# A change to a kernel

A Trainium2 kernel in raw Bass. Each change is traced through the code before it is run; then its result is given, and at the end why.

## The inputs

From the reference program:

~~~python
D_MODEL = 1024
BATCH = 1
SEQ = 256
DEPTH = 1
MIX_WIDTH = D_MODEL
MLA_WIDTH = MIX_WIDTH // 2
RET_WIDTH = MIX_WIDTH - MLA_WIDTH
MLA_HEADS = 4
MLA_NOPE_DIM = 128
MLA_ROPE_DIM = 64
MLA_QK_DIM = MLA_NOPE_DIM + MLA_ROPE_DIM
MLA_V_DIM = MLA_WIDTH // MLA_HEADS
MLA_Q_RANK = 256
MLA_KV_RANK = 128
Q_BLOCK = 128
RET_HEADS = 4
RET_HEAD_DIM = RET_WIDTH // RET_HEADS
RET_CHUNK = 128
MEM_TOKENS = 256
CROSS_HEADS = 4
CROSS_HEAD_DIM = D_MODEL // CROSS_HEADS
N_GROUPS = 4
EXPERTS_PER_GROUP = 8
N_EXPERTS = N_GROUPS * EXPERTS_PER_GROUP
TOP_K = 2
EXPERT_FF = 256
ROPE_BASE = 10000.0
EPS = 1e-6
NEG_INF = -1e30
IN_SPLITS = (MLA_Q_RANK, MLA_KV_RANK, MLA_ROPE_DIM, RET_WIDTH, RET_WIDTH, RET_WIDTH, RET_WIDTH)
IN_COLS = sum(IN_SPLITS)
DEPTH_2 = 2
HEAD_DIM = 64
FOX_HEADS = 8
FOX_WIDTH = FOX_HEADS * HEAD_DIM
POOL_GROUPS = 4
POOL_WINDOWS = (2, 4, 8, 16)
POOL_WIDTH = D_MODEL - FOX_WIDTH
POOL_GROUP_DIM = POOL_WIDTH // POOL_GROUPS
RWKV_HEADS = D_MODEL // HEAD_DIM
def setup_inputs(seed=0):
    out = dict(first_inputs(seed))
    for name, value in second_inputs(seed + 1).items():
        if name != "x":
            out[name + "_2"] = value
    return out
def setup_inputs(seed=0):
    import zlib
    import numpy as np
    out = dict(_drawn_inputs(seed))
    spreads = {}
    factors = {'mla_q_norm_g': 7.082,
     'mla_kv_norm_g': 8.0,
     'mla_q_qk_g': 8.0,
     'mla_k_qk_g': 8.0,
     'ret_gn_g': 13.815,
     'cross_norm_g': 8.0,
     'mem_norm_g': 4.01,
     'cross_q_qk_g': 4.271,
     'cross_k_qk_g': 4.673,
     'hy_f_bias_2': 21.808,
     'hy_q_gain_2': 118.944,
     'hy_k_gain_2': 123.4,
     'rw_k_k_2': 200.0,
     'rw_ln_b_2': 200.0,
     'moe_norm_g': 8.0,
     'router_b_group': 8.0,
     'router_b_expert': 8.0,
     'ffn_norm_2': 3.246,
     'hy_pool_scale_2': 33.063,
     'rw_w0_2': 3.654,
     'rw_w1_2': 8.0,
     'rw_w2_2': 8.0,
     'rw_a0_2': 2.776,
     'rw_a1_2': 3.354,
     'rw_a2_2': 3.321,
     'rw_k_a_2': 20.662,
     'rw_r_k_2': 2.979,
     'rw_ln_w_2': 44.842}
    for name, (base, spread) in spreads.items():
        noise = np.random.default_rng([zlib.crc32(name.encode()), seed]).standard_normal(out[name].shape)
        drawn = base * np.exp(spread * noise) if base else spread * noise
        out[name] = __import__('jax').numpy.asarray(drawn.astype(out[name].dtype))
    for name, factor in factors.items():
        out[name] = (out[name] * factor).astype(out[name].dtype)
    return out
~~~

## The kernel

This version passes the check below. Parts that the changes do not touch are left out, as marked.

~~~python
import itertools
from contextlib import ExitStack
import numpy as np
import concourse.bass as bass
from concourse import mybir
F32 = mybir.dt.float32
R32 = mybir.dt.float32r
I32 = mybir.dt.int32
ALU = mybir.AluOpType
ACT = mybir.ActivationFunctionType
AX = mybir.AxisListType
P = 128
S = 256
T = S // P
D = 1024
KD = D // P
# ... lines 17 to 20 left out
QK = ND + RD
IN1 = QR + KVR + RD + 4 * RW
G, EPG, FF = 4, 8, 256
FH, HD, FW = 8, 64, 512
# ... lines 25 to 27 left out
RH = D // HD
GN_EPS = 64e-5
CH = 64
GL, DL = 160, 64
CONST = {}
def _constants():
    i = np.arange(P)
    parts = {}
    parts["ident"] = np.eye(P)
    causal = np.where(i[None, :] <= i[:, None], 0.0, NEG)
    parts["cmask"] = np.concatenate([causal, np.zeros((P, P)), causal], 1)
    half = 64
    parts["invf"] = np.repeat((10000.0 ** (-np.arange(half, dtype=np.float64) / half))[None], P, 0)
    lg = np.log(1.0 - 2.0 ** (-5.0 - np.arange(H)))
    dec = np.zeros((P, H, 3, P))
    for h in range(H):
        d = i[None, :] - i[:, None]
        diag = np.where(d >= 0, np.exp(np.maximum(d, 0) * lg[h]), 0.0)
        dec[:, h, 0] = diag
        dec[:, h, 1] = np.exp((d + P) * lg[h])
        dec[:, h, 2] = diag
    parts["decay"] = (dec * P ** -0.5).reshape(P, -1)
    pool = np.zeros((P, 4, 3, P))
    j = np.arange(S)
    for g, w in enumerate(POOLS):
        m = np.where((j[:, None] <= j[None, :]) & (j[:, None] > j[None, :] - w), 1.0, 0.0)
        m = m / np.minimum(j + 1, w)[None, :] - np.eye(S)
# ... lines 55 to 57 left out
    parts["pool"] = pool.reshape(P, -1)
    sel = np.zeros((P, FH, P))
    for h in range(FH):
        sel[h, h] = 1.0
    parts["sel"] = sel.reshape(P, -1)
    parts["tri"] = (i[:, None] <= i[None, :]).astype(float)
    parts["ones"] = np.ones((P, P))
    blk = i // CH
    same = blk[:, None] == blk[None, :]
    strict = same & (i[:, None] < i[None, :])
    incl = same & (i[:, None] <= i[None, :])
# ... lines 69 to 75 stand in the diff
    parts["rwcum"] = c * (incl - half_to_mid)
    parts["rwcumx"] = c * (strict - half_to_mid)
    parts["rwends"] = np.concatenate([(c * (incl - half_to_mid))[:, CH - 1::CH], (c * half_to_mid)[:, CH - 1::CH]], 1)
    parts["eye2"] = np.concatenate([np.eye(CH)] * 2, 0)
    lv = []
    b = 1
    ic = np.arange(CH)
    while b < CH:
# ... lines 84 to 86 left out
    eye = np.eye(CH)
    parts["rwlev"] = np.concatenate([np.concatenate([eye - m for m in lv[1:]], 1)] * 2, 0)
    parts["rwlevT"] = np.concatenate([eye - lv[0].T] * 2, 0)
    parts["strictP"] = (i[:, None] < i[None, :]).astype(float)
    parts["iota"] = np.repeat(np.arange(P)[None], P, 0)
    parts["gidx"] = np.repeat(np.arange(8)[None], P, 0)
    out, at = [], 0
    for k, v in parts.items():
        CONST[k] = (at, at + v.shape[1])
        at += v.shape[1]
        out.append(v.astype(np.float32))
    return np.ascontiguousarray(np.concatenate(out, 1))
# ... lines 99 to 108 left out
def build(nc, out, phases="ABCDEFGO", **A):
    ctx = ExitStack()
    with ctx:
# ... lines 112 to 124 left out
        def sem(name):
            if name not in sems:
                sems[name] = ctx.enter_context(nc.semaphore(name))
            return sems[name]
# ... lines 129 to 137 left out
        full = {r: sem(f"full_{r}") for r in RINGS}
        moved = {r: sem(f"moved_{r}") for r in RINGS}
# ... lines 140 to 144 left out
        def fill(pe, ring, name):
            n, size = filled[ring], len(RINGS[ring])
            filled[ring] += 1
            jobs[name] = (ring, n)
            if n >= size:
                pe.wait_ge(moved[ring], moves(ring, n - size + 1))
            return RINGS[ring][n % size]
        def take(eng, ring, name):
            n = taken[ring]
            assert jobs[name] == (ring, n), (name, jobs[name], ring, n)
            taken[ring] += 1
            eng.wait_ge(full[ring], n + 1)
            return RINGS[ring][n % len(RINGS[ring])]
        def peek(eng, name):
            ring, n = jobs[name]
            eng.wait_ge(full[ring], n + 1)
            return RINGS[ring][n % len(RINGS[ring])]
        def await_moved(eng, *names):
            need = {}
            for name in names:
                ring, n = jobs[name]
                need[ring] = max(need.get(ring, 0), n + 1)
            for ring, n in need.items():
                eng.wait_ge(moved[ring], moves(ring, n))
# ... lines 169 to 172 left out
        SLOT, SLOTS, MORE = 2048, 8, 9
        WORK = 26496
        arena = sb_both("arena", SLOTS * SLOT + WORK)
        ring_w, work = arena[:, 0:SLOTS * SLOT], arena[:, SLOTS * SLOT:]
        rounded_at["ring_w"], rounded_at["work"] = rounded_at["arena"], rounded_at["arena"] + 4 * SLOTS * SLOT
# ... lines 178 to 185 left out
        def slot_view(slots, parts, kt, cols, as_rounded=False):
            if slots[0] < SLOTS:
                name, base, at = "ring_w", ring_w, slots[0] * SLOT
            elif slots[0] < 13:
                name, base, at = "work", work, EXTRA + (slots[0] - SLOTS) * SLOT
            elif slots[0] < 15:
                name, base, at = "work", work, 6144 + (slots[0] - 13) * SLOT
# ... lines 193 to 196 left out
            return base[0:parts, at:at + kt * cols].rearrange("p (k n) -> p k n", k=kt)
# ... lines 198 to 206 left out
        def unit(name, src, kt, cols, parts=P, slot=None, pieces=None):
            s = next_slot[0] if slot is None else slot
            next_slot[0] = (s + 1) % SLOTS
            views[name] = (s,), parts, kt, cols
# ... lines 211 to 222 left out
        def stream(sp, names):
            for name in names:
# ... lines 225 to 232 left out
                if name.startswith("w_ro."):
                    await_moved(sp, "Z1.0.1")
# ... lines 235 to 334 left out
        def norm_act(act, u, src, xn=xn, sq=sq, dst_stat=0, ready=None, by_row=False):
            for t in range(T):
# ... lines 337 to 341 left out
                to, x_ = xn[:, t], src[:, t]
                if by_row:
                    to, x_ = to.rearrange("q (k p) -> q p k", k=KD), x_.rearrange("q (p k) -> q p k", k=KD)
# ... lines 345 to 354 left out
        def norm_pe(pe, u, xn=xn, tiles=range(T), ring="D"):
# ... lines 356 to 367 left out
        def norm_half_dve(dve, u, gain, t, half, hT=hT, gi=0, gains=None):
# ... lines 369 to 378 left out
        def norm_linear(pe, u, name, n_cols, rings, first=True, between=None):
# ... lines 380 to 400 left out
        def part_high_act(act, name, n):
# ... lines 402 to 406 left out
            nc.scalar.copy(part_high(name, n), unit_view(f"{name}.{c}.{k0}")).then_inc(sem("w_high"), 1)
# ... lines 408 to 415 left out
        def norm_split_dve(dve, u, gain, t, gi=0, halves=range(2)):
            tok = slice(t * P, (t + 1) * P)
# ... lines 418 to 424 left out
        def rounded_linear(pe, u, name, rings, order, ahead_of={}):
            rest = range(2, parts_of(name)[-1][0] + 1)
            for c, t in order + [(c, t) for c in rest for t in range(T)]:
# ... lines 428 to 431 left out
                tok = slice(t * P, (t + 1) * P)
# ... lines 433 to 453 left out
        def row_dma(eng, name, r):
            src = A[name]
            axes = "abc"[:len(src.shape)]
            flat = src.rearrange(" ".join(axes) + " -> (" + " ".join(axes) + ")") if len(axes) > 1 else src
            eng.dma_start(rows_in[COL[name]:COL[name] + r, :], flat.rearrange("(r c) -> r c", c=P)).then_inc(sem("rows_in"), 16)
# ... lines 459 to 490 left out
            nc.tensor.transpose(ps[:, 0:NROWS], rows_in[0:NROWS, :], ident[0:NROWS, 0:NROWS]).then_inc(full["D"], 1)
        def start_dve(dve):
            ps = take(dve, "D", "cols")
            nc.vector.tensor_copy(cols[:, 0:NROWS], ps[:, 0:NROWS]).then_inc(moved["D"], 1)
# ... lines 495 to 521 left out
        def rope(eng, ve, link, x, n, half, t, scratch, step, done=None):
# ... lines 523 to 684 left out
        def mixA_act(act):
# ... lines 686 to 716 left out
            for c, w_ in ((0, 512), (1, 256)):
                ps = take(act, "A", f"uq.{c}.0")
                nc.scalar.copy(qk[:, 0, 0].rearrange("p h d -> p (h d)")[:, c * 512:c * 512 + w_], ps[:, 0:w_]).then_inc(moved["A"], 1)
            for c in range(2):
# ... lines 721 to 723 left out
                nc.scalar.copy(val[:, 0, 2 * c:2 * c + 2], v[:, :, ND:]).then_inc(moved["A"], 1)
# ... lines 725 to 731 left out
            for j in range(2):
                for kind, dst, n in (("nopeT", nopeT, P), ("ropeT", ropeT, RD)):
                    ps = take(act, "A", f"{kind}.{j}.0")
                    nc.scalar.copy(dst[0:n, j, 0:2], ps[0:n, :].rearrange("p (a b) -> p a b", a=2)).then_inc(moved["A"], 1)
# ... lines 736 to 767 left out
        def mixA_dve(dve):
# ... lines 769 to 798 left out
                nc.vector.tensor_copy(qk[:, 1, 0].rearrange("p h d -> p (h d)")[:, c * 512:c * 512 + w_], ps[:, 0:w_]).then_inc(moved["D"], 1)
# ... lines 800 to 803 left out
                nc.vector.tensor_copy(val[:, 1, 2 * c:2 * c + 2], v[:, :, ND:]).then_inc(moved["D"], 1)
# ... lines 805 to 807 left out
            for t in range(T):
                q_ = qk[:, t].rearrange("p j h d -> p (j h) d")
                s_ = scr[:, 0:8 * QK].rearrange("p (a b) -> p a b", a=8)
# ... lines 811 to 836 left out
                    nc.vector.tensor_copy(dst[0:n, j, 2:4], ps[0:n, :].rearrange("p (a b) -> p a b", a=2)).then_inc(moved["D"], 1)
# ... lines 838 to 858 left out
                nc.vector.tensor_copy(ro[:, t].rearrange("p h d -> p (h d)"), ps[:, :]).then_inc(moved["D"], 1)
# ... lines 860 to 1064 left out
        def stepT_act(act, u, i, down_done, o="", per=1):
# ... lines 1066 to 1068 left out
            nc.scalar.copy(actT[:, i % 2].rearrange("p a b -> p (a b)"), ps[:, 0:FF]).then_inc(moved["TT" + o], 1)
# ... lines 1070 to 1285 left out
        def moe_y_act(act, q):
# ... lines 1287 to 1290 left out
            for c in range(2):
                act.wait_ge(sem("down_moe"), 2 * q + c + 1)
                nc.scalar.copy(ysb[:, c * 512:(c + 1) * 512], RINGS["Y"][0][c][:, :]).then_inc(moved["Y"], 1)
# ... lines 1294 to 1322 left out
        def moe_dve(dve):
# ... lines 1324 to 1338 left out
                V.tensor_copy(logit[:, t], ps[:, 0:36]).then_inc(moved["D"], 1)
# ... lines 1340 to 1349 left out
            mine, other = bc(bias8, EPG, 3), bc(bias8, EPG, 2)
# ... lines 1351 to 1380 left out
            V.tensor_copy(place_of, by_tile).then_inc(moved["D"], 1)
            ps = take(dve, "D", "count")
            V.tensor_copy(count, ps[:, 0:NE]).then_inc(moved["D"], 1)
# ... lines 1384 to 1480 left out
        def add_swiglu(ph, u, layer, after, fenced, gu_slots=GU_SLOTS, d_slots=D_SLOTS):
# ... lines 1482 to 1497 left out
            def cut(dve, piece_no):
# ... lines 1499 to 1514 left out
                s_ = slice(piece * k, (piece + 1) * k)
                split(h[:, s_], low_slot(j)[:, s_], low_slot(j, False)[:, s_], sem(f"cut_{u}"))
            def gu3_pe(pe, i, middle):
# ... lines 1518 to 1520 left out
                tok = slice(t * P, (t + 1) * P)
# ... lines 1522 to 1601 left out
            def input_dve(dve, t):
                for half in range(2):
                    ring = "DN"[t]
                    ps = take(dve, ring, f"hT_{u}.{t}.{half}")
                    h4, tok = slice(half * 4, half * 4 + 4), slice(t * P, (t + 1) * P)
# ... lines 1607 to 1610 left out
                    split(hTh[:, h4, tok], hTl[:, h4, tok], hT[:, h4, tok], sem(f"input_cut_{u}"))
# ... lines 1612 to 1730 left out
        def fox_act(act):
# ... lines 1732 to 1757 left out
            for p in range(FH // 2):
                act.wait_ge(sem("fnmax"), p + 1)
                for h in (2 * p, 2 * p + 1):
                    for t, (lo, hi) in enumerate(((0, P), (P, 3 * P))):
# ... lines 1762 to 1784 left out
        def fox_dve(dve):
# ... lines 1786 to 1811 left out
            def turned_qk():
                dve.wait_ge(sem("zeros"), 4)
                dve.wait_ge(sem("gains_in"), 80)
                for t in range(T):
                    for j in range(2):
                        ps = take(dve, "D", f"fT.{j}.{t}")
                        v = ps[:, :].rearrange("p (k n) -> p k n", k=4)
                        s_ = slice(t * P, (t + 1) * P)
                        if j == 0:
                            V.tensor_scalar(fqz[0:HD, 0::2, s_], v[0:HD], cols[0:HD, P:P + 1], None, ALU.mult)
                            V.tensor_scalar(fqz[HD:, 1::2, s_], v[HD:], cols[HD:, P:P + 1], None, ALU.mult).then_inc(moved["D"], 1)
                        else:
                            V.tensor_scalar(fkT[:, :, s_], v, cols[:, P + 1:P + 2], None, ALU.mult).then_inc(moved["D"], 1)
# ... lines 1825 to 1840 left out
            V.tensor_scalar(ncumT[0:FH], ps[0:FH, P:3 * P], -1.0, None, ALU.mult).then_inc(moved["D"], 1)
# ... lines 1842 to 1847 left out
            def pair_scores_dve(p):
                pair = slice(2 * p, 2 * p + 2)
                for h in (2 * p, 2 * p + 1):
                    ps = take(dve, "D", f"fscore.{h}")
                    for t, (lo, hi) in enumerate(((0, P), (P, 3 * P))):
# ... lines 1853 to 1856 left out
                L(V.tensor_reduce(fst[:, 4, pair], fsc[:, pair, 0:P], AX.X, ALU.max, negate=True))
                V.tensor_reduce(fst[:, 5, pair], fsc[:, pair, P:], AX.X, ALU.max, negate=True).then_inc(sem("fnmax"), 1)
            def pair_probs_dve(p):
                pair = slice(2 * p, 2 * p + 2)
                dve.wait_ge(sem("fexp"), 4 * p + 4)
                L(V.reciprocal(fst[:, 6:8, pair], fst[:, 6:8, pair]))
                for t, (lo, hi) in enumerate(((0, P), (P, 3 * P))):
                    V.tensor_tensor(fsc[:, pair, lo:hi], fsc[:, pair, lo:hi], bc(fst[:, 6 + t, pair], hi - lo, 2),
# ... lines 1865 to 1867 left out
                V.tensor_tensor(mixT[:, p, :], ps[:, 0:S], gateT[:, p, :], ALU.mult).then_inc(moved["D"], 1)
# ... lines 1869 to 1887 left out
        k_ = view(10240, T, D)
        v_ = view(12288, T, D)
        a_ = view(14336, T, D)
        s_ = view(16384, T, D)
# ... lines 1892 to 1902 left out
        R0 = ring_w[:, 0:4 * SLOT]
        RB = ring_w[:, 4 * SLOT:8 * SLOT]
        AR = [R0[:, 0:2048].rearrange("p (q j n) -> p q j n", q=8, j=2), view(0, 8, 2, P)]
        BK = [R0[:, 2048:4096].rearrange("p (q j n) -> p q j n", q=8, j=2), view(2048, 8, 2, P)]
        NM = [R0[:, 4096:8192].rearrange("p (h n) -> p h n", h=RH), view(4096, RH, 256)]
        MV = [R0[:, 2048:3072].rearrange("p (h n) -> p h n", h=RH), view(2048, RH, HD)]
# ... lines 1909 to 1915 stand in the diff
        in_ring = lambda at: at
        in_work = lambda at: SLOTS * SLOT + at
        MV_AT = (in_ring(2048), in_work(2048))
        NM_AT = (in_ring(4096), in_work(4096))
        RT_AT = in_ring(4 * SLOT)
        YI_AT = tuple(in_ring(4 * SLOT + 1024 * (1 + t)) for t in range(T))
        def two_blocks(w, first, second):
            one = arena[w, first:first + HD]
            return bass.AP(tensor=one.tensor, offset=one.offset, ap=[one.ap[0], [second - first, 2], [1, HD]])
        HALVES = (slice(0, CH), slice(CH, P))
# ... lines 1926 to 1930 left out
        NP_ = RH // 2
        if "F" in phases:
            FWORK = work[:, 20480:23552]
            lw1, la1 = (FWORK[:, o:o + KD * DL].rearrange("p (k n) -> p k n", k=KD) for o in (0, 512))
            lw2, la2 = FWORK[:, 1024:2048], FWORK[:, 2048:3072]
            def key_units(name, w):
                for i, (c, k0) in enumerate(((0, 0), (0, 4), (1, 0), (1, 4))):
# ... lines 1938 to 1945 left out
            key_units("w_rv", dram2("rw_w_v_2"))
# ... lines 1947 to 1950 left out
            for i, (c, k0) in enumerate(((0, 0), (0, 4), (1, 0), (1, 4))):
# ... lines 1952 to 1955 left out
        KEYS = ("w_rk", "w_rr", "w_rv")
# ... lines 1957 to 1959 left out
        x_high = {"w_rk": view_r(18432, KD, S), "w_rr": rounded4("const", pool_at), "w_rv": view_r(18432, KD, S)}
        x_low = {"w_rk": view_r(6144, KD, S), "w_rr": view_r(4096, KD, S), "w_rv": view_r(6144, KD, S)}
# ... lines 1962 to 1964 left out
        def w_count(name, c, k0):
            return COUNT_FROM["w_rk"] + 4 * KEYS.index(name) + QUARTERS.index((c, k0)) + 1
        def high_act(act, name, c, k0):
            _, _, slots, value = units[unit_at[f"{name}.{c}.{k0}"]]
            act.wait_ge(arrived[slots[0]], value)
            if name == "w_rk":
                act.wait_ge(sem("down_f0"), 16 + 2 * QUARTERS.index((c, k0)))
            nc.scalar.copy(w_high(name, c, k0), unit_view(f"{name}.{c}.{k0}")).then_inc(sem("w_high"), 1)
# ... lines 1973 to 1977 left out
        def key_linear(pe, name, rings, x_ready, second=None):
            order = [(0, 0), (1, 0), (0, 1), (1, 1)] if second is not None else [(0, 0), (0, 1), (1, 0), (1, 1)]
            for c, t in order:
                if second is not None and (c, t) == (1, 0):
                    second()
                tok = slice(t * P, (t + 1) * P)
                ps = fill(pe, rings[t], f"{name}.{c}.{t}")
                for k in range(KD):
# ... lines 1986 to 1991 left out
                    mm = three_passes(ps[:, :], (x_high[name][:, k, tok], x_low[name][:, k, tok]),
# ... lines 1993 to 1997 left out
        def rwkv_pe(pe):
# ... lines 1999 to 2018 left out
            for i, (name, lowT) in enumerate((("lw", wlow), ("la", alow)), 1):
# ... lines 2020 to 2032 left out
            def cumulative(t):
                for c in range(2):
                    for which in ("rwcum", "rwcumx"):
                        ps = fill(pe, "A", f"{which}.{c}.{t}")
                        nc.tensor.matmul(ps[:, :], C(which), s_[:, t, c * 512:(c + 1) * 512],
# ... lines 2038 to 2040 left out
            for t in range(T):
                for q in range(NP_):
                    o = (q * T + t) * 4
                    sq_ = s_[:, t, q * P:(q + 1) * P]
                    mm = nc.tensor.matmul(ps[:, o:o + 4], sq_, C("rwends"), start=True, stop=True)
            mm.then_inc(full["D"], 1)
            key_linear(pe, "w_rv", "AA", lambda t, half: pe.wait_ge(sem("x_low"), COUNT_FROM["f"] + 6))
# ... lines 2048 to 2054 left out
                                 start=True, stop=False)
            for t, c, ps in gates:
                nc.tensor.matmul(ps[:, :], glow[0:GL - P, 1, t * P:(t + 1) * P],
                                 w2[0:GL - P, 1, c * 512:(c + 1) * 512], start=False, stop=True).then_inc(full["A"], 1)
            turn_pe(pe, 0)
            products_pe(pe, 0)
# ... lines 2061 to 2066 stand in the diff
            inverse_start_pe(pe, 1)
# ... lines 2068 to 2073 stand in the diff
            turn_output_pe(pe, 0)
            scan_pe(pe, 3)
            def outputs(t):
                if t:
                    turn_output_pe(pe, t)
                await_moved(pe, f"ryT.{t}.1")
# ... lines 2080 to 2084 left out
        def turn_pe(pe, t):
            pe.wait_ge(sem("hats"), t + 1)
            for g in range(4):
                for kind, (x0, x1) in (("AR", (s_, r_)), ("BK", (a_, k_))):
                    ps = fill(pe, "A", f"{kind}.{t}.{g}")
                    for q in range(2):
                        o = (2 * g + q) * P
                        for j, src in enumerate((x0, x1)):
                            mm = nc.tensor.transpose(ps[:, (2 * q + j) * P:(2 * q + j + 1) * P], src[:, t, o:o + P], ident)
                    mm.then_inc(full["A"], 1)
        def products_pe(pe, t):
            for g in range(4):
                await_moved(pe, f"BK.{t}.{g}")
                pair = [fill(pe, "D", f"NM.{t}.{g}.{par}") for par in range(2)]
                for q in range(2):
# ... lines 2100 to 2109 stand in the diff
            ps = fill(pe, ring, f"{name}.{t}.{half}")
            for h in range(8):
                for w in HALVES:
                    mm = nc.tensor.matmul(ps[w, h * HD:(h + 1) * HD], lhs(w, 8 * half + h), rhs(w, 8 * half + h),
                                          start=True, stop=True)
            mm.then_inc(full[ring], 1)
# ... lines 2116 to 2125 stand in the diff
                for r, rows in enumerate(HALVES):
                    for x, cols_ in enumerate(HALVES):
                        h = 8 * half + 2 * j + x
                        mm = nc.tensor.matmul(out(pair[r], cols_, j), lhs(rows, h), rhs(rows, h), start=True, stop=True)
                        if j == 3 and x:
                            mm.then_inc(full[ring], 1)
        def level_pe(pe, t, lv):
            E = EL[lv % 2]
            one_block = lambda ps, c, j: ps[c, j * HD:(j + 1) * HD]
            for half in range(2):
                if lv == 0:
                    await_moved(pe, f"X2.{t}.{half}")
                    blocks_pe(pe, "D", "Q0", t, half, lambda w, h: NM[t][w, h, 0:CH], lambda w, h: E[w, h])
                    blocks_pe(pe, "A", "RY0", t, half, lambda w, h: E[w, h], lambda w, h: NM[t][w, h, 0:CH])
# ... lines 2140 to 2143 left out
                if lv == LEVELS - 1:
                    blocks_pe(pe, "A", f"RY{lv}", t, half, lambda w, h: E[w, h], lambda w, h: Yi[t][w, h])
                    continue
                crossed_pe(pe, "D", f"Q{lv}.{t}", half, lambda r, h: RT[r, h], lambda r, h: E[r, h], one_block)
                if lv < LEVELS - 2:
                    crossed_pe(pe, "A", f"RY{lv}.{t}", half, lambda r, h: E[r, h],
                               lambda r, h: two_blocks(r, RT_AT + h * HD, YI_AT[t] + h * HD),
# ... lines 2151 to 2153 left out
        def chunks_pe(pe, t):
            tok = lambda x, w, h: x[w, t, h * HD:(h + 1) * HD]
            for half in range(2):
                await_moved(pe, f"RY{LEVELS - 1}.{t}.{half}", f"Mv.{t}.{half}")
                for g in (2 * half, 2 * half + 1):
                    ps = fill(pe, "A", f"UG.{t}.{g}")
                    for i in range(4):
                        h = 4 * g + i
                        for w in HALVES:
                            mm = nc.tensor.matmul(ps[w, i * P:(i + 1) * P].rearrange("p (b n) -> p b n", b=2), Yi[t][w, h],
                                                  two_blocks(w, MV_AT[t] + h * HD, in_work(16384 + t * D + h * HD)),
                                                  start=True, stop=True)
# ... lines 2166 to 2203 stand in the diff
            t, c = ch // 2, ch % 2
            await_moved(pe, f"Z1.{t}.1")
            pe.wait_ge(sem("state"), ch)
            w = HALVES[c]
            pair = [fill(pe, "D", f"yS.{ch}.{par}") for par in range(2)]
            for q in range(NP_):
                for par, p in enumerate(HALVES):
                    mm = nc.tensor.matmul(pair[par][w, q * HD:(q + 1) * HD], HT[p, q, w], SS[p, ch % 2, q],
# ... lines 2212 to 2214 left out
            if ch < 3:
                pair = [fill(pe, "D", f"S.{ch}.{par}") for par in range(2)]
                for q in range(NP_):
                    for par, p in enumerate(HALVES):
                        mm = nc.tensor.matmul(pair[par][p, q * HD:(q + 1) * HD], WZ[p, c, q, 0:HD], SS[p, ch % 2, q],
# ... lines 2220 to 2222 left out
        def rwkv_act(act):
            norm_act(act, "f", X, ready=lambda t: await_moved(act, "y_f0") if t else act.wait_ge(sem("added_f0"), 1))
            def x_high_act(name, x, count, tok=slice(0, S), half=slice(0, KD)):
                act.wait_ge(sem("xi"), count)
                nc.scalar.copy(x_high[name][:, half, tok], x[:, half, tok]).then_inc(sem("x_high"), 1)
            for t in range(T):
                for half in range(2):
                    x_high_act("w_rk", xi[0], 2 * t + half + 1, slice(t * P, (t + 1) * P), slice(4 * half, 4 * half + 4))
# ... lines 2231 to 2233 left out
            for c in range(2):
                copy_chunk_act(act, f"w_rk.{c}.0", k_[:, 0, c * 512:(c + 1) * 512])
            for name, lowT, fn in (("lw", wlow, ACT.Tanh), ("la", alow, ACT.Copy)):
# ... lines 2237 to 2240 left out
                for c in range(2):
                    for t in range(T):
                        ps = take(act, "A", f"{name}.{c}.{t}")
                        dst = s_ if name == "lw" else a_
# ... lines 2245 to 2250 left out
            x_high_act("w_rv", xi[0], 8)
            high_act(act, "w_rv", 0, 0)
            high_act(act, "w_rv", 0, 4)
            copy_chunk_act(act, "w_rr.1.0", r_[:, 0, 512:1024])
            act.wait_ge(sem("xi"), 9)
            for t in range(T):
                if t:
                    act.wait_ge(sem("hats"), t)
                for c in range(2):
                    w = slice(c * 512, (c + 1) * 512)
# ... lines 2261 to 2265 left out
                if t == 0:
                    high_act(act, "w_rv", 1, 0)
                    high_act(act, "w_rv", 1, 4)
                    for c in range(2):
                        for t_ in range(T):
                            copy_chunk_act(act, f"w_rv.{c}.{t_}", v_[:, t_, c * 512:(c + 1) * 512])
            act.wait_ge(sem("fsum"), 1)
            nc.scalar.activation(fch, fch, ACT.Exp).then_inc(sem("fch"), 1)
            ps = take(act, "A", "glow")
            nc.scalar.activation(glow[:, 0], ps[:, 0:S], ACT.Sigmoid)
            nc.scalar.activation(glow[0:GL - P, 1], ps[0:GL - P, S:], ACT.Sigmoid).then_inc(moved["A"], 1)
            for t in range(T):
                if t:
# ... lines 2279 to 2293 stand in the diff
        def turn_act(act, t):
            for g in range(4):
# ... lines 2296 to 2306 stand in the diff
                    ps = take(act, "A", f"RY{lv}.{t}.{half}")
                    to = Yi[t] if lv else RT
                    nc.scalar.copy(flat(to[:, 8 * half:8 * half + 8]), ps[:, :]).then_inc(moved["A"], 1)
                    continue
                peek(act, f"RY{lv}.{t}.{half}.1")
                for r in range(2):
                    ps = take(act, "A", f"RY{lv}.{t}.{half}.{r}")
                    if lv < LEVELS - 2:
                        nc.scalar.copy(turned_blocks(half, r, YI_AT[t]),
                                       ps[:, :].rearrange("p (b j n) -> p b j n", b=2, j=4)).then_inc(moved["A"], 1)
                    else:
                        nc.scalar.copy(Yi[t][:, 8 * half + r:8 * half + 8:2],
                                       ps[:, 0:256].rearrange("p (j n) -> p j n", j=4)).then_inc(moved["A"], 1)
# ... lines 2320 to 2326 stand in the diff
        def rwkv_pool(pool):
            norm_pool(pool, "f")
            L = links["pool"]
            pool.wait_ge(sem("rstd_f"), T)
            nc.gpsimd.memset(wlow[HD:HD + 1], 1.0).then_inc(sem("low_ones"), 1)
# ... lines 2332 to 2346 left out
        def rwkv_rows(sp):
            for i, name in enumerate(("rw_k_k_2", "rw_k_a_2", "rw_r_k_2", "rw_ln_w_2", "rw_ln_b_2")):
                src = A[name] if name != "rw_r_k_2" else A[name].rearrange("a h d -> a (h d)")
                sp.dma_start(rows5[:, i], src.to_broadcast([P, D])).then_inc(sem("rows5_in"), 16)
        def rwkv_dve(dve):
            L, V = links["dve"], nc.vector
            def shift(i, tiles=range(T), half=slice(0, KD)):
                if i >= 2:
                    peek(dve, ("w_rk.1.1", "lwlow", "lalow", "w_rr.1.1")[i - 2])
                mu = ORDER[i][1]
                tok = slice(tiles[0] * P, (tiles[-1] + 1) * P)
                for k in range(KD)[half]:
                    last = V.scalar_tensor_tensor(xi[i % 2][:, k, tok], dxT[:, k, tok], col("rw_mu_2", 1, 8 * mu + k),
                                                  hT[:, k, tok], ALU.mult, ALU.add)
                last.then_inc(sem("xi"), 1)
            def x_low_dve(name, x, count, tok=slice(0, S), half=slice(0, KD)):
                dve.wait_ge(sem("x_high"), count)
                V.tensor_tensor(x_low[name][:, half, tok], x[:, half, tok], x_high[name][:, half, tok].bitcast(F32),
                                ALU.subtract).then_inc(sem("x_low"), 1)
            halves = slice(0, 4), slice(4, 8)
            for t in range(T):
                first = max(1, t * P)
                for half in range(2):
# ... lines 2370 to 2374 left out
                    L(V.tensor_tensor(dxT[:, hk, first:(t + 1) * P], hT[:, hk, first - 1:(t + 1) * P - 1],
                                      hT[:, hk, first:(t + 1) * P], ALU.subtract))
                    shift(0, (t,), hk)
                for half in range(2):
                    x_low_dve("w_rk", xi[0], 2 * t + half + 1, slice(t * P, (t + 1) * P), halves[half])
# ... lines 2380 to 2385 left out
            for c in range(2):
                copy_chunk_dve(dve, f"w_rk.{c}.1", k_[:, 1, c * 512:(c + 1) * 512])
# ... lines 2388 to 2398 left out
            x_low_dve("w_rv", xi[0], 5)
            low_dve(dve, "w_rv", 0, 0)
            low_dve(dve, "w_rv", 0, 4)
            copy_chunk_dve(dve, "w_rr.1.1", r_[:, 1, 512:1024])
            shift(5)
            low_dve(dve, "w_rv", 1, 0)
            low_dve(dve, "w_rv", 1, 4)
            ps = take(dve, "D", "fraw")
            V.tensor_copy(fraw.rearrange("p q t c -> p (q t c)"), ps[:, 0:64]).then_inc(moved["D"], 1)
# ... lines 2408 to 2414 left out
            h16 = lambda v: v.rearrange("p (h d) -> p h d", h=RH)
            await_moved(dve, "w_rk.1.0", "w_rk.1.1", "w_rr.1.0", "w_rr.1.1", "la.1.1")
            for t in range(T):
                r, k, a, s = r_[:, t], k_[:, t], a_[:, t], s_[:, t]
# ... lines 2419 to 2432 left out
                peek(dve, "fraw")
# ... lines 2434 to 2438 left out
            peek(dve, "g.1.1")
# ... lines 2440 to 2457 left out
            moments_dve(dve, 1, range(RH))
# ... lines 2459 to 2463 left out
                V.tensor_tensor(x_, x_, ps[:, :], ALU.add).then_inc(moved["D"], 1)
# ... lines 2465 to 2471 left out
                V.tensor_tensor(x_, x_, ps[:, :], ALU.add).then_inc(moved["D"], 1)
# ... lines 2473 to 2478 left out
        def products_dve(dve, t):
            V = nc.vector
            for half in range(2):
                for g in (2 * half, 2 * half + 1):
                    for par in range(2):
                        ps = take(dve, "D", f"NM.{t}.{g}.{par}")
                        V.tensor_tensor(NM[t][:, 4 * g + par:4 * g + 4:2], ps[:, :].rearrange("p (h n) -> p h n", h=2),
                                        bc(C("rwmask"), 2, 1), ALU.mult).then_inc(moved["D"], 1)
                await_moved(dve, f"NM.{t}.{2 * half + 1}.1")
                h8 = slice(8 * half, 8 * half + 8)
                links["dve"](V.tensor_tensor(NM[t][:, h8, 0:CH], NM[t][:, h8, 0:CH], bc(C("eye2"), 8, 1), ALU.add))
                V.tensor_tensor(Yi[t][:, h8], NM[t][:, h8, 0:CH], bc(C("rwlevT"), 8, 1), ALU.mult).then_inc(sem("Y2"), 1)
        def level_dve(dve, t, lv):
            V = nc.vector
            E, mask = EL[(lv + 1) % 2], C("rwlev")[:, lv * CH:(lv + 1) * CH]
# ... lines 2494 to 2496 left out
                    V.tensor_tensor(E[:, 8 * half:8 * half + 8], eight(ps), bc(mask, 8, 1), ALU.mult).then_inc(moved["D"], 1)
# ... lines 2498 to 2502 left out
        def chunks_dve(dve, t):
            V = nc.vector
            for half in range(2):
                q4 = slice(4 * half, 4 * half + 4)
                for c, w in enumerate(HALVES):
                    ps = take(dve, "D", f"HW{c}.{t}.{half}")
# ... lines 2509 to 2514 stand in the diff
        def first_state_dve(dve):
            await_moved(dve, "Z1.0.1")
            dve.wait_ge(sem("fch"), 1)
            nc.vector.tensor_tensor(SS[:, 1], WZ[:, 0, :, HD:], bc(fch[:, 0], HD, 2), ALU.mult).then_inc(sem("state"), 1)
        def scan_dve(dve, ch):
            V = nc.vector
            t, c = ch // 2, ch % 2
            w = HALVES[c]
            await_moved(dve, f"y.{t}.1")
            for par in range(2):
                ps = take(dve, "D", f"yS.{ch}.{par}")
                y = r_[w, t].rearrange("p (q x d) -> p q x d", q=NP_, x=2)[:, :, par]
                V.tensor_tensor(y, y, ps[w, :].rearrange("p (q d) -> p q d", q=NP_), ALU.add).then_inc(moved["D"], 1)
            if ch < 3:
                for par, p in enumerate(HALVES):
                    ps = take(dve, "D", f"S.{ch}.{par}")
# ... lines 2531 to 2540 left out
        def variance_dve(dve, t):
            for h in range(RH):
# ... lines 2543 to 2545 left out
        bn_y = rst[:, 12:18].rearrange("p a b -> p (a b)").rearrange("p (h s) -> p h s", h=RH)
        mv_y = [rst[:, a:a + 2].rearrange("p a b -> p (a b)").rearrange("p (h s) -> p h s", h=RH) for a in (18, 20)]
        gated_bias = [k_[:, 0], a_[:, 0]]
        def gates_pool(pool):
            L = links["pool"]
            h16 = lambda v: v.rearrange("p (h d) -> p h d", h=RH)
            await_moved(pool, "Z1.0.1", "g.1.1")
            for t in range(T):
                b = gated_bias[t]
                L(nc.gpsimd.tensor_tensor(h16(b), h16(v_[:, t]), bc(rst[:, 4 + t], HD, 2), ALU.mult))
# ... lines 2556 to 2559 left out
        def group_norm(link, e, t, rstd_ready):
            h16 = lambda v: v.rearrange("p (h d) -> p h d", h=RH)
# ... lines 2562 to 2575 left out
        def sp_stream(sp):
# ... lines 2577 to 2586 left out
            if "F" in phases:
                at, rows = unit_at["lora"], unit_at["w_rv.0.0"]
# ... lines 2589 to 2591 left out
                peek(sp, "la.1.1")
# ... lines 2593 to 2631 left out
def kernel(**inputs):
# ... lines 2633 to 2636 left out
    for name, a in list(inputs.items()) + [("const_table", CONSTANTS)]:
        a = np.ascontiguousarray(a)
# ... lines 2639 to 2646 left out
~~~

## The check

Each version is built for the chip and then run in the instruction-level simulator with its race detector on. The run must end, and the outputs must be finite and agree with the reference within bounds. A version can fail by a data race, a semaphore race, a deadlock, NaN or inf, wrong values, a read of memory that it has not written, or a refusal by the build. The simulator fills memory that was never written with NaN and refuses most reads of bytes that still belong to an earlier tile. The race detector takes semaphore waits and drains, with what follows from them, as order. Queue order serves between TensorE's matmuls and transposes, except in the row-tile case below; on another engine it does not order a compute instruction's write after an earlier compute instruction's read, whatever the distance. It also counts as data races, when nothing orders them, two engines on one PSUM bank and 32-partition quadrant, reads included; two matmuls from different row tiles of one tiling mode into one bank and quadrant; and two Pool instructions in which different Q7 cores both read or both write the same 16 partitions, the cores being counted from each operand's start partition. A wait on an engine's compute instruction covers its earlier compute instructions. Most reads of SBUF or PSUM bytes last written under another tensor's name are refused, padding included.

## Change 1, to the kernel above

~~~diff
--- before.py
+++ after.py
@@ -69,7 +69,7 @@
     ii = i % CH
     strict_c = ii[:, None] < np.arange(CH)[None, :]
     incl_c = ii[:, None] <= np.arange(CH)[None, :]
-    parts["rwmask"] = np.concatenate([-1.0 * strict_c, incl_c, strict_c, incl_c], 1).astype(float)
+    parts["rwmask"] = np.concatenate([-1.0 * strict_c, strict_c, incl_c, incl_c], 1).astype(float)
     mid = blk * CH + CH // 2 - 1
     half_to_mid = (same & (i[:, None] <= mid[None, :])).astype(float)
     c = -np.exp(-0.5)
@@ -1909,7 +1909,9 @@
         RT = RB[:, 0:1024].rearrange("p (h n) -> p h n", h=RH)
         Yi = [RB[:, 1024 * (1 + t):1024 * (2 + t)].rearrange("p (h n) -> p h n", h=RH) for t in range(T)]
         EL = [RB[:, o:o + 1024].rearrange("p (h n) -> p h n", h=RH) for o in (3072, 4096)]
-        UG = RB[:, 4096:6144].rearrange("p (h n) -> p h n", h=RH)
+        UG = RB[:, 4096:5120].rearrange("p (h n) -> p h n", h=RH)
+        UV = [x.rearrange("p (h n) -> p h n", h=RH) for x in (RB[:, 5120:6144], work[:, 22528:23552])]
+        BKEY = [x.rearrange("p (h n) -> p h n", h=RH) for x in (R0[:, 3072:4096], work[:, 3072:4096])]
         HT = RB[:, 6144:7168].rearrange("p (q n) -> p q n", q=8)
         SS = RB[:, 7168:8192].rearrange("p (b q n) -> p b q n", b=2, q=8)
         WZ = view(20480, 2, 8, P)
@@ -2061,6 +2063,8 @@
             inverse_start_pe(pe, 0)
             for lv in range(LEVELS):
                 level_pe(pe, 0, lv)
+                if lv == 0:
+                    values_pe(pe, 0)
             turn_pe(pe, 1)
             products_pe(pe, 1)
             chunks_pe(pe, 0)
@@ -2068,6 +2072,7 @@
             for lv in range(LEVELS):
                 level_pe(pe, 1, lv)
                 if lv == 0:
+                    values_pe(pe, 1)
                     scan_pe(pe, 1)
             chunks_pe(pe, 1)
             scan_pe(pe, 2)
@@ -2100,10 +2105,11 @@
                     for j in range(2):
                         for w in HALVES:
                             for par, p in enumerate(HALVES):
-                                o = 256 * q + P * j
-                                mm = nc.tensor.matmul(pair[par][w, o:o + P].rearrange("p (x n) -> p x n", x=2),
-                                                      BK[t][p, 2 * g + q, j, w], AR[t][p, 2 * g + q, :, w],
-                                                      start=True, stop=True)
+                                c = HALVES.index(w)
+                                to = HALVES[1 - c] if j else w
+                                four = pair[par][to, 256 * q:256 * q + 256].rearrange("p (x n) -> p x n", x=4)
+                                mm = nc.tensor.matmul(four[:, j:3 + c:2 + c - j], BK[t][p, 2 * g + q, j, w],
+                                                      AR[t][p, 2 * g + q, :, w], start=True, stop=True)
                                 if q and j and w is HALVES[1]:
                                     mm.then_inc(full["D"], 1)
         def blocks_pe(pe, ring, name, t, half, lhs, rhs):
@@ -2116,10 +2122,19 @@
         def inverse_start_pe(pe, t):
             for half in range(2):
                 await_moved(pe, f"NM.{t}.{2 * half + 1}.1")
-                blocks_pe(pe, "A", "Mv", t, half, lambda w, h: NM[t][w, h, 2 * CH:3 * CH],
-                          lambda w, h: v_[w, t, h * HD:(h + 1) * HD])
                 pe.wait_ge(sem("Y2"), 2 * t + half + 1)
                 blocks_pe(pe, "A", "X2", t, half, lambda w, h: Yi[t][w, h], lambda w, h: C("eye2")[w])
+        def values_pe(pe, t):
+            pe.wait_ge(sem("swapped"), (32, 192)[t])
+            for half in range(2):
+                ps = fill(pe, "A", f"Mv.{t}.{half}")
+                for i in range(8):
+                    h = 8 * half + i
+                    for c, w in enumerate(HALVES):
+                        other = HALVES[1 - c]
+                        mm = nc.tensor.matmul(ps[w, i * HD:(i + 1) * HD], NM[t][other, h, CH:2 * CH], UV[c][other, h],
+                                              start=True, stop=True)
+                mm.then_inc(full["A"], 1)
         def crossed_pe(pe, ring, name, half, lhs, rhs, out):
             pair = [fill(pe, ring, f"{name}.{half}.{r}") for r in range(2)]
             for j in range(4):
@@ -2166,38 +2181,32 @@
                     mm.then_inc(full["A"], 1)
             for half in range(2):
                 await_moved(pe, f"UG.{t}.{2 * half + 1}")
-                ps = fill(pe, "A", f"y.{t}.{half}")
-                for i in range(8):
-                    h = 8 * half + i
-                    o = slice(i * HD, (i + 1) * HD)
-                    for w in HALVES:
-                        nc.tensor.matmul(ps[w, o], NM[t][w, h, CH:2 * CH], UG[w, h, 0:HD], start=True, stop=False)
-                    for w in HALVES:
-                        mm = nc.tensor.matmul(ps[w, o], NM[t][w, h, 3 * CH:], tok(v_, w, h), start=False, stop=True)
-                mm.then_inc(full["A"], 1)
                 pair = [fill(pe, "D", f"HW{c}.{t}.{half}") for c in range(2)]
                 for q in range(4):
                     for c, w in enumerate(HALVES):
                         for par, p in enumerate(HALVES):
                             h = 8 * half + 2 * q + par
-                            mm = nc.tensor.matmul(pair[c][p, q * P:(q + 1) * P].rearrange("p (b n) -> p b n", b=2),
-                                                  UG[w, h, HD:],
-                                                  two_blocks(w, NM_AT[t] + h * 256 + CH, in_work(14336 + t * D + h * HD)),
+                            mm = nc.tensor.matmul(pair[c][p, q * P:(q + 1) * P].rearrange("p (b n) -> p b n", b=2), UG[w, h],
+                                                  two_blocks(w, NM_AT[t] + h * 256 + (2 + c) * CH, in_work(14336 + t * D + h * HD)),
                                                   start=True, stop=True)
                             if q == 3 and par:
                                 mm.then_inc(full["D"], 1)
+            pe.wait_ge(sem("swapped"), 96 * (t + 1))
+            for half in range(2):
+                ps = fill(pe, "A", f"y.{t}.{half}")
+                for i in range(8):
+                    h = 8 * half + i
+                    for c, w in enumerate(HALVES):
+                        mm = nc.tensor.matmul(ps[w, i * HD:(i + 1) * HD], NM[t][:, h, (2 + c) * CH:(3 + c) * CH], UV[c][:, h],
+                                              start=True, stop=True)
+                mm.then_inc(full["A"], 1)
                 pair = [fill(pe, "D", f"Z{c}.{t}.{half}") for c in range(2)]
                 for q in range(4):
-                    for c, w in enumerate(HALVES):
+                    for c in range(2):
                         for par, p in enumerate(HALVES):
                             h = 8 * half + 2 * q + par
-                            nc.tensor.matmul(pair[c][p, q * HD:(q + 1) * HD], tok(a_, w, h), UG[w, h, 0:HD],
-                                             start=True, stop=False)
-                    for c, w in enumerate(HALVES):
-                        for par, p in enumerate(HALVES):
-                            h = 8 * half + 2 * q + par
-                            mm = nc.tensor.matmul(pair[c][p, q * HD:(q + 1) * HD], tok(k_, w, h), tok(v_, w, h),
-                                                  start=False, stop=True)
+                            mm = nc.tensor.matmul(pair[c][p, q * HD:(q + 1) * HD], BKEY[c][:, h], UV[c][:, h],
+                                                  start=True, stop=True)
                             if q == 3 and par:
                                 mm.then_inc(full["D"], 1)
         def scan_pe(pe, ch):
@@ -2279,15 +2288,24 @@
                     act.wait_ge(sem("hats"), 2)
                 for c in range(2):
                     copy_chunk_act(act, f"g.{c}.{t}", g_[:, t, c * 512:(c + 1) * 512])
+            swapped_values_act(act, 0)
             turn_act(act, 0)
             inverse_start_act(act, 0)
             for lv in range(LEVELS):
                 level_act(act, 0, lv)
+                if lv == 0:
+                    values_act(act, 0)
             turn_act(act, 1)
+            swapped_keys_act(act, 0)
             chunks_act(act, 0)
+            peek(act, "Z1.0.1")
+            swapped_values_act(act, 1)
+            swapped_keys_act(act, 1)
             inverse_start_act(act, 1)
             for lv in range(LEVELS):
                 level_act(act, 1, lv)
+                if lv == 0:
+                    values_act(act, 1)
             chunks_act(act, 1)
         def flat(x):
             return x.rearrange("p h n -> p (h n)")
@@ -2296,11 +2314,22 @@
                 for kind, to in (("AR", AR), ("BK", BK)):
                     ps = take(act, "A", f"{kind}.{t}.{g}")
                     nc.scalar.copy(to[t][:, 2 * g:2 * g + 2].rearrange("p q j n -> p (q j n)"), ps[:, :]).then_inc(moved["A"], 1)
+        def swapped_values_act(act, t):
+            for c, w in enumerate(HALVES):
+                act.dma_start(flat(UV[c][HALVES[1 - c]]), v_[w, t]).then_inc(sem("swapped"), 16)
+        def swapped_keys_act(act, t):
+            peek(act, f"NM.{1}.3.1")
+            for c, w in enumerate(HALVES):
+                act.dma_start(flat(BKEY[c][w]), a_[w, t]).then_inc(sem("swapped"), 16)
+                act.dma_start(flat(BKEY[c][HALVES[1 - c]]), k_[w, t]).then_inc(sem("swapped"), 16)
+        def values_act(act, t):
+            for half in range(2):
+                ps = take(act, "A", f"Mv.{t}.{half}")
+                nc.scalar.copy(flat(MV[t][:, 8 * half:8 * half + 8]), ps[:, :]).then_inc(moved["A"], 1)
         def inverse_start_act(act, t):
             for half in range(2):
-                for name, to in (("Mv", MV[t]), ("X2", EL[0])):
-                    ps = take(act, "A", f"{name}.{t}.{half}")
-                    nc.scalar.copy(flat(to[:, 8 * half:8 * half + 8]), ps[:, :]).then_inc(moved["A"], 1)
+                ps = take(act, "A", f"X2.{t}.{half}")
+                nc.scalar.copy(flat(EL[0][:, 8 * half:8 * half + 8]), ps[:, :]).then_inc(moved["A"], 1)
         def level_act(act, t, lv):
             for half in range(2):
                 if lv in (0, LEVELS - 1):
@@ -2320,7 +2349,10 @@
         def chunks_act(act, t):
             for g in range(4):
                 ps = take(act, "A", f"UG.{t}.{g}")
-                nc.scalar.copy(flat(UG[:, 4 * g:4 * g + 4]), ps[:, :]).then_inc(moved["A"], 1)
+                u, both = slice(4 * g, 4 * g + 4), ps[:, :].rearrange("p (h b n) -> p h b n", h=4, b=2)
+                for c, w in enumerate(HALVES):
+                    nc.scalar.copy(UV[c][w, u], both[w, :, 0])
+                nc.scalar.copy(UG[:, u], both[:, :, 1]).then_inc(moved["A"], 1)
             for half in range(2):
                 ps = take(act, "A", f"y.{t}.{half}")
                 nc.scalar.copy(r_[:, t, 512 * half:512 * half + 512], ps[:, :]).then_inc(moved["A"], 1)
@@ -2509,6 +2541,8 @@
                     v = ps[:, :].rearrange("p (q n) -> p q n", q=4)
                     V.tensor_tensor(HT[:, q4, w], v[:, :, 0:HD], AR[t][:, q4, 1, w], ALU.add)
                     V.tensor_tensor(WZ[:, c, q4, 0:HD], v[:, :, HD:], bc(C("eye2"), 4, 1), ALU.add).then_inc(moved["D"], 1)
+            for half in range(2):
+                q4 = slice(4 * half, 4 * half + 4)
                 for c in range(2):
                     ps = take(dve, "D", f"Z{c}.{t}.{half}")
                     V.tensor_copy(WZ[:, c, q4, HD:], ps[:, 0:256].rearrange("p (q n) -> p q n", q=4)).then_inc(moved["D"], 1)
~~~

### Trace

1. Hunks in order.
 - `rwmask`: column blocks become [-strict, strict, incl, incl].
 - Buffers: `UG` shrinks to RB[4096:5120]. `UV` takes RB[5120:6144] and work[22528:23552]. `BKEY` takes R0[3072:4096] and work[3072:4096].
 - `rwkv_pe`: `values_pe` is added after level 0 of each t.
 - `products_pe`: output blocks and halves are permuted in the `NM` banks of ring D.
 - `inverse_start_pe`: loses `Mv`, which moves to `values_pe`, with waits on `swapped`.
 - `chunks_pe`: y and Z become K=128 matmuls over `UV`, `NM` and `BKEY`; HW uses block 2+c.
 - ACT: DMAs bump `swapped`; `values_act` is added; `chunks_act` splits its copies.
 - `chunks_dve`: Z is taken after both HW halves.

2. Products layout. `four[:, j:3+c:2+c-j]` gives these blocks:
 - j=0, c=0: 0:3:2, blocks 0 and 2, rows half 0.
 - j=0, c=1: 0:4:3, blocks 0 and 3, rows half 1.
 - j=1, c=0: 1:3:1, blocks 1 and 2, rows half 1.
 - j=1, c=1: 1:4:2, blocks 1 and 3, rows half 0.
 Every block of both halves is written once. Block 2 holds B·R over K·R for chunk 0; block 3 holds K·R over B·R for chunk 1. The mask has strict on block 1 and incl on 2 and 3, and it depends only on `ii`. Consistent. The contraction half p selects bank `pair[par]`, so one bank sees one row tile.

3. Do the consumers use the right halves? `UV[c][HALVES[1-c]]` receives `v_[w, t]`, and `UV[c][w, u]` receives U. y for c=0 multiplies block 2 (B·R over K·R) by U over v. For c=1, block 3 is K·R over B·R and `UV[1]` is v over U. `BKEY[c][w]` is a_, the other half is k_, so Z sums a·U and k·v. `Mv` uses block 1 of `other`, which holds K·A of chunk c, with `UV[c][other]`. HW reads block 2+c in rows w, which is B·R. The arithmetic is right.

4. PSUM. In `values_pe` row half 1 writes rows half 0 and the reverse: different row tiles, but different quadrants of the bank. HW keeps row half w to bank `pair[c]`. y and Z have K=128. Every matmul is start and stop, so the Trainium skill's rule that a start clears a bank's written bits per quadrant hurts no open sum.

5. Ring orders. A on PE for t=0: X2 twice, RY0 twice, Mv twice, then later levels. ACT: `inverse_start_act`, level 0, `values_act`: same order. In chunks: UG four times, y twice on both. D: HW of both halves, then Z of both; `chunks_dve` now has the same order. No mismatch.

6. `swapped` counts. values(0) gives 32, keys(0) 96, values(1) 128, keys(1) 192. Could the wait at 32 be met by keys? keys(0) is behind `peek(act, f"NM.{1}.3.1")`, which follows PE's wait of 32. Could 96 be met by values(1)? Those follow `peek(act, "Z1.0.1")`, after PE passed 96. The last waits ask for 192, the total. Each wait asks for a full sum.

7. Does the first DMA read finished `v_`? ACT wrote `v_` through `copy_chunk_act`, and queue order is not completion. However, `fill` makes PE's later ring A fills wait for earlier moves. The g group opens four fills, and the g matmuls read `glow`, which ACT produced after those copies; ACT then takes g.1.1. The exact wait for `glow` stands in left-out lines, so it is not closed by a printed line, but ring reuse with four banks would order it too.

8. Would ACT hang at the new peeks? NM.1.3.1 needs AR/BK of t=1, which `turn_act(act, 1)` already moved, and DVE's D moves. Z1.0.1 needs `swapped` 96 and UG moved, both issued earlier by ACT. `values_pe(pe, 1)` waits 192, issued before `inverse_start_act(act, 1)`. No cycle.

9. `chunks_act`: the two `UV` copies precede the `UG` copy that increments `moved["A"]`, and PE's wait on that covers earlier ACT work. `UG` now spans only the `EL[1]` bytes, as its first half did before. `UV[0]`'s bytes lie above `EL`, ending at `HT`'s 6144, so early writing hits no printed inversion buffer. `UV[1]` lies above `WZ` (20480 to 22528), on `la2` and `r_k`, whose reads precede the `hats` 2 that ACT waits for.

10. `BKEY` at t=0. R0[3072:4096] was the upper half of `BK[0]`, work[3072:4096] the upper half of `BK[1]`. Both are read only by products, complete at NM.1.3.1. `MV` occupies 2048:3072 only. `gates_pool` overwrites k_ after moved Z1.0.1, when the DMAs reading it have been counted by PE. Ordered.

11. `BKEY` at t=1. The pair is indexed by chunk c, not by tile, so `swapped_keys_act(act, 1)` writes R0[3072:4096] again and Z of t=1 reads it. Formerly the t=1 buffers `AR[1]`, `BK[1]`, `NM[1]`, `MV[1]` lay in work, and R0 was dead once tile 0's chunks ended. Who else relies on that? The stream says `if name.startswith("w_ro."):` then `await_moved(sp, "Z1.0.1")`. That wait is unchanged by the diff. It releases the output weights exactly when tile 0's Z has been moved.

12. Where do the w_ro units land? The `unit` lines are left out. The printed sizes still narrow it. A D×D weight is 8×1024 = 8192 words per partition, four slots of 2048, and R0 is slots 0 to 3. Slots 4 to 7 are RB, holding `Yi`, `HT` and `SS` to the end. Work from 0 to 8192 and from 10240 to 22528 is largely held by t=1 products, k_, v_, a_, s_ and `WZ`. So R0 is the space that the Z1.0.1 wait guards, and R0[3072:4096] is the second half of slot 1.

13. Consequence on that placement: SP's DMA into slot 1 waits on DVE's moved Z1.0.1; ACT's key DMAs wait on PE's full Z1.0.1. Nothing orders the two writes, nor SP's write against the Z matmuls of t=1 that read `BKEY[0]`. No later wait on SP for Z1.1.1 or `swapped` is printed.

14. Weighing. Arithmetic, rings, counters and PSUM all close. The remaining fault is the reuse of R0 for tile 1 while the w_ro loads are released after tile 0. It rests on the slot of w_ro, inferred from sizes and the unchanged wait. The forecast is a data race between the w_ro load and `BKEY[0]` at t=1; wrong weights would follow, but the detector meets the race first. If w_ro lay elsewhere, the version would be expected to pass.

Verdict before the run: it fails with a data race (chance of passing: 30 in 100).

### Result

The version failed with a data race.

~~~text
RaceCondition: Single-core race (core 0)
WRITE(arena) without proper synchronization with prior op WRITE(arena) that updates swapped to 144, but this WRITE only waited on swapped >= 96. Both are SDMA packets (numbered per (queue, engine) ring, over the whole run, in the order their producers registered them): prior is packets on HWDGE queue of Activation (qActDynamicHW) engines 0,1,2,3,4,5,6,7,8,9,10,11,12,13,14,15 (#13 on engine 0); current is packets on HWDGE queue of SP (qSPDynamicHW) engines 0,1,2,3,4,5,6,7,8,9,10,11,12,13,14,15 (#230 on engine 0): different DMA queues, and nothing but a waited semaphore orders packets across que [cut]
Prior Instruction I-9724 : ACT DMACopy wait:S[full_D]>=144 out=[dt.float32@arena_set+3072:[[42880, 64], [1, 1024]]] in=[dt.float32@arena_set+31744:[[42880, 64], [1, 1024]]] queue=qActDynamicHW mode=Copy oob_is_err=True cce_op=AluOpType.bypass single_packet=False ant_dge_precooked=False  update:S[swapped]+=16
Current Instruction I-13259 :  SP DMACopy wait:S[full_D]>=154 out=[dt.float32@arena_set+2048:[[42880, 128], [512, 4], [1, 512]]] in=[dt.float32@rw_w_o_2_set+524288:[[1024, 128], [131072, 4], [1, 512]]] queue=qSPDynamicHW mode=Copy oob_is_err=True cce_op=AluOpType.bypass single_packet=False ant_dge_precooked=True  update:S[arrived_1]+=16
~~~

## Trying a fix

Step 11, with the placement of steps 12 and 13, found this fault. I-9724, `swapped` reaching 144, is the first DMA of `swapped_keys_act(act, 1)` into `BKEY[0]` at 3072. I-13259 loads `rw_w_o_2` into 2048 of the arena, knowing only `swapped` 96. Moving tile 1's key into `AR[1]`'s dead A blocks keeps the early release.

~~~diff
--- before.py
+++ after.py
@@ -1912,5 +1912,6 @@
         UG = RB[:, 4096:5120].rearrange("p (h n) -> p h n", h=RH)
         UV = [x.rearrange("p (h n) -> p h n", h=RH) for x in (RB[:, 5120:6144], work[:, 22528:23552])]
-        BKEY = [x.rearrange("p (h n) -> p h n", h=RH) for x in (R0[:, 3072:4096], work[:, 3072:4096])]
+        key_ring, key_work = (x.rearrange("p (q n) -> p q n", q=8) for x in (R0[:, 3072:4096], work[:, 3072:4096]))
+        BKEY = [[key_ring, key_work], [AR[1][:, :, 0], key_work]]
         HT = RB[:, 6144:7168].rearrange("p (q n) -> p q n", q=8)
         SS = RB[:, 7168:8192].rearrange("p (b q n) -> p b q n", b=2, q=8)
@@ -2206,5 +2207,5 @@
                         for par, p in enumerate(HALVES):
                             h = 8 * half + 2 * q + par
-                            mm = nc.tensor.matmul(pair[c][p, q * HD:(q + 1) * HD], BKEY[c][:, h], UV[c][:, h],
+                            mm = nc.tensor.matmul(pair[c][p, q * HD:(q + 1) * HD], BKEY[t][c][:, 4 * half + q, p], UV[c][:, h],
                                                   start=True, stop=True)
                             if q == 3 and par:
@@ -2321,6 +2322,6 @@
             peek(act, f"NM.{1}.3.1")
             for c, w in enumerate(HALVES):
-                act.dma_start(flat(BKEY[c][w]), a_[w, t]).then_inc(sem("swapped"), 16)
-                act.dma_start(flat(BKEY[c][HALVES[1 - c]]), k_[w, t]).then_inc(sem("swapped"), 16)
+                for to, src in ((w, a_), (HALVES[1 - c], k_)):
+                    act.dma_start(BKEY[t][c][to], src[w, t].rearrange("p (q n) -> p q n", q=8)).then_inc(sem("swapped"), 16)
         def values_act(act, t):
             for half in range(2):
~~~

Tile 1 no longer writes or reads R0. `products_pe(pe, 1)` finishes with the A blocks of `AR[1]` before NM.1.3.1 completes, and HT uses only its R blocks. Head h stays at pair `4 * half + q`, half `p`, and the DMA counts remain 32, 96, 128 and 192. The risks are a left-out user of work 0 to 2048 before Z of tile 1, and another race behind the first, perhaps on `UV`. A pass is more likely than not. Chance of passing: 77 in 100.

The patched version passed the check.

The run confirms that, with tile 1's first key buffer in the A blocks of `AR[1]`, the detector finds no race and the outputs agree; the patched version was not run on a chip. The patch cures the fault: the shared bytes are gone, with no wait added. It gives up neither the early weight release nor a part of the change. Waiting for Z1.1.1 on SP would also order the writes, at the price of that early release.

## Why change 1 failed

The deciding rule is in the message, and the Trainium skill's DMA page agrees: only a waited semaphore orders DMAs across queues. SP's release covers tile 0, while the wait for the full count stands in `values_pe(pe, 1)`, later than anything SP waited on. Before the change no printed tile 1 buffer lay in R0, so the same release sufficed. On a chip, keys could spoil the weights or weights the keys; not run.

The trace in hindsight. The forecast was right, by the true cause. Steps 11 to 13 decided it, though step 12 placed the weights by sizes because the `unit` lines are left out; the message's `arrived_1` and arena+2048 settle that for the reported load.

Step 11 is false in "exactly when tile 0's Z has been moved": the reported SP load also waits for `full_D` 154. NM.1.3.1 is 144; four HW and four Z fills make Z1.0.1 152, so 154 is two fills later. The line for that wait is left out, and it still covers no `swapped` beyond 96.

Step 7 rested on left-out lines and a guessed "four banks". The patched version leaves the waits before the `v_` DMAs as they were and passed, so the detector found order enough there; the printed lines alone do not show which wait gives it.

To carry over. When a change gives a later tile's data a place in a buffer formerly dead after the first tile, check every load into that buffer whose release wait was set for the first tile. Issue of a DMA, or an earlier count of its semaphore, does not order its landing.
